# A change to a kernel

A Trainium2 kernel in Tile. Each change is traced through the code before it is run; then its result is given, and at the end why.

## The inputs

From the reference program:

~~~python
D_MODEL = 1024
BATCH = 1
SEQ = 1024
DEPTH = 1
ATT_HEADS = 16
ATT_KV_HEADS = 4
ATT_GROUP = ATT_HEADS // ATT_KV_HEADS
ATT_HEAD_DIM = 64
WINDOW = 128
DN_HEADS = 8
DN_HEAD_DIM = 128
CONV_K = 4
CHUNK = 64
D_FF = 4 * D_MODEL
ATT_Q_W = ATT_HEADS * ATT_HEAD_DIM
ATT_KV_W = ATT_KV_HEADS * ATT_HEAD_DIM
DN_W = DN_HEADS * DN_HEAD_DIM
IN_SPLITS = (ATT_Q_W, ATT_KV_W, ATT_KV_W, DN_W, DN_W, DN_W, DN_W, DN_HEADS, DN_HEADS, D_MODEL, D_MODEL)
D_IN = ATT_Q_W + 2 * ATT_KV_W + 4 * DN_W + 2 * DN_HEADS + 2 * D_MODEL
ALPHA = (2 * DEPTH) ** 0.25
BETA_INIT = (8 * DEPTH) ** -0.25
LN_EPS = 1e-5
RMS_EPS = 1e-6
ADA_SCALE = 0.2
kernel_name = "hybrid_swa_sink_gdn_parallel_deepnorm_adaln"
_drawn_inputs = setup_inputs
def setup_inputs(seed: int = 0) -> dict:
    key = jax.random.key(seed)
    ks = jax.random.split(key, 24)
    nrm = jax.random.normal
    L, D = DEPTH, D_MODEL
    dt = jnp.exp(jax.random.uniform(ks[8], (L, DN_HEADS), minval=np.log(1e-3), maxval=np.log(1e-1)))
    return {
        "x": nrm(ks[0], (BATCH, SEQ, D), jnp.float32),
        "c": nrm(ks[1], (BATCH, D), jnp.float32),
        "w_ada": nrm(ks[2], (L, D, 6 * D), jnp.float32) * (ADA_SCALE * D ** -0.5),
        "b_ada": nrm(ks[3], (L, 6 * D), jnp.float32) * 0.01,
        "w_in": nrm(ks[4], (L, D, D_IN), jnp.float32) * D ** -0.5,
        "conv_w": nrm(ks[5], (L, CONV_K, 3 * DN_W), jnp.float32) * CONV_K ** -0.5,
        "a_log": jnp.log(jax.random.uniform(ks[6], (L, DN_HEADS), minval=1.0, maxval=16.0)),
        "dt_bias": dt + jnp.log(-jnp.expm1(-dt)),
        "sinks": nrm(ks[7], (L, ATT_HEADS), jnp.float32),
        "dn_norm_w": 1.0 + 0.02 * nrm(ks[9], (L, DN_HEAD_DIM), jnp.float32),
        "w_oa": nrm(ks[10], (L, ATT_Q_W, D), jnp.float32) * ATT_Q_W ** -0.5,
        "w_ob": nrm(ks[11], (L, DN_W, D), jnp.float32) * DN_W ** -0.5,
        "w_out": nrm(ks[12], (L, D, D), jnp.float32) * (BETA_INIT * D ** -0.5),
        "ln1_g": 1.0 + 0.02 * nrm(ks[13], (L, D), jnp.float32),
        "ln1_b": 0.02 * nrm(ks[14], (L, D), jnp.float32),
        "w_ff1": nrm(ks[15], (L, D, D_FF), jnp.float32) * D ** -0.5,
        "b_ff1": 0.02 * nrm(ks[16], (L, D_FF), jnp.float32),
        "w_ff2": nrm(ks[17], (L, D_FF, D), jnp.float32) * (BETA_INIT * D_FF ** -0.5),
        "b_ff2": 0.02 * nrm(ks[18], (L, D), jnp.float32),
        "ln2_g": 1.0 + 0.02 * nrm(ks[19], (L, D), jnp.float32),
        "ln2_b": 0.02 * nrm(ks[20], (L, D), jnp.float32),
    }
def setup_inputs(seed=0):
    import zlib
    import numpy as np
    out = dict(_drawn_inputs(seed))
    spreads = {}
    factors = {'b_ada': 4.918,
     'sinks': 200.0,
     'dn_norm_w': 24.949,
     'ln1_b': 2.77,
     'b_ff1': 4.669,
     'b_ff2': 4.067,
     'ln2_g': 22.849,
     'ln2_b': 23.695,
     'w_oa': 4.531,
     'ln1_g': 2.677}
    for name, (base, spread) in spreads.items():
        noise = np.random.default_rng([zlib.crc32(name.encode()), seed]).standard_normal(out[name].shape)
        drawn = base * np.exp(spread * noise) if base else spread * noise
        out[name] = __import__('jax').numpy.asarray(drawn.astype(out[name].dtype))
    for name, factor in factors.items():
        out[name] = (out[name] * factor).astype(out[name].dtype)
    return out
~~~

## The kernel

This version passes the check below. Parts that the changes do not touch are left out, as marked.

~~~python
import heapq
from contextlib import ExitStack
import concourse.bass as bass
import concourse.tile as tile
from concourse import mybir
from concourse._compat import with_exitstack
from concourse.masks import make_identity
F32 = mybir.dt.float32
F32R = mybir.dt.float32r
BF16 = mybir.dt.bfloat16
AF = mybir.ActivationFunctionType
ALU = mybir.AluOpType
AX = mybir.AxisListType
PSUM = bass.MemoryType.PSUM
DRAM = bass.MemoryType.DRAM
P = 128
D = 1024
S = 1024
KT = D // P
NT = S // P
HALF = 512
D_FF = 4096
ALPHA = 2.0 ** 0.25
LN_EPS = 1e-5
RMS_EPS = 1e-6
NEG = -1e30
C_QA, C_KA, C_VA, C_DQ, C_DK, C_DV, C_Z, C_B, C_GA, C_GB = (
    0, 1024, 1280, 1536, 2560, 3584, 4608, 5632, 5648, 6672)
@with_exitstack
def hybrid_layer_kernel(ctx: ExitStack, tc: tile.TileContext,
# ... lines 31 to 40 left out
    V, A, G, T = nc.vector, nc.scalar, nc.gpsimd, nc.tensor
    const = ctx.enter_context(tc.tile_pool(name="const", bufs=1))
    wp = ctx.enter_context(tc.tile_pool(name="wp", bufs=4))
    big = ctx.enter_context(tc.tile_pool(name="big", bufs=1))
    ps = ctx.enter_context(tc.tile_pool(name="ps", bufs=2, space=PSUM))
    dram = ctx.enter_context(tc.tile_pool(name="dram", bufs=1, space=DRAM))
    def psum(tag, bufs, name=None):
        return ps.tile([P, HALF], F32, tag=tag, bufs=bufs, name=name or tag)
    def mm_tile():
        return psum("mm", 3)
    def bc(ap, shape):
        return ap.to_broadcast(shape)
    attn_d = dram.tile([KT, P, S], F32, name="attn_d")
    ta_d = dram.tile([KT, P, S], F32, name="ta_d")
    ga_d = dram.tile([KT, P, S], F32, name="ga_d")
    gb_d = dram.tile([KT, P, S], F32, name="gb_d")
    og_d = dram.tile([KT, P, S], F32, name="og_d")
    kt_d = dram.tile([8, P, S], F32, name="kt_d")
    kd_d = dram.tile([8, P, S], F32, name="kd_d")
    e_d = dram.tile([8, P, S], F32, name="e_d")
    re_d = dram.tile([8, P, S], F32, name="re_d")
    md_d = dram.tile([8, 2, NT, 64, 64], F32, name="md_d")
    l21_d = dram.tile([8, 64, NT, 64], F32, name="l21_d")
    tt_d = dram.tile([8, 2, NT, 64, 64], F32, name="tt_d")
    t_d = dram.tile([8, 2, NT, 64, 64], F32, name="t_d")
    r_d = dram.tile([NT, P, D], F32, name="r_d")
    gt_d = dram.tile([2, D], F32, name="gt_d")
    res_d = dram.tile([NT, P, D], F32, name="res_d")
    ident = const.tile([P, P], F32, name="ident")
    make_identity(nc, ident)
    ones = const.tile([P, P], F32, name="ones")
    V.memset(ones, 1.0)
    tri = const.tile([P, P], F32, name="tri")
    G.affine_select(out=tri, in_=ones, pattern=[[1, P]], compare_op=ALU.is_ge, fill=0.0,
                    base=0, channel_multiplier=-1)
    sgt = const.tile([P, P], F32, name="sgt")
    G.affine_select(out=sgt, in_=ones, pattern=[[-1, P]], compare_op=ALU.is_gt, fill=0.0,
                    base=0, channel_multiplier=1)
    amask = const.tile([P, 2 * P], F32, name="amask")
# ... lines 80 to 84 left out
    eps_ln = const.tile([P, 1], F32, name="eps_ln")
    V.memset(eps_ln, LN_EPS)
    eps_rms = const.tile([P, 1], F32, name="eps_rms")
    V.memset(eps_rms, RMS_EPS)
    eps_q = const.tile([P, 1], F32, name="eps_q")
    V.memset(eps_q, RMS_EPS * P * RMS_EPS)
    c_col = const.tile([P, KT], F32, name="c_col")
    nc.sync.dma_start(out=c_col, in_=c.rearrange("(k p) -> p k", p=P))
    rows_a = wp.tile([P, P], F32, tag="wl", name="rows_a")
    rows_b = wp.tile([P, P], F32, tag="wl", name="rows_b")
# ... lines 95 to 97 left out
    for src, n in ((b_ada, 48), (ln1_g, KT), (ln1_b, KT), (b_ff1, D_FF // P), (dn_norm_w, 1)):
# ... lines 99 to 101 left out
    cols = const.tile([P, P], F32, name="cols")
    convc = const.tile([P, P], F32, name="convc")
    for dst, src in ((cols, rows_a), (convc, rows_b)):
        t = psum("a", 2)
        T.transpose(t[:, 0:P], src, ident)
        V.tensor_copy(out=dst, in_=t[:, 0:P])
# ... lines 108 to 110 left out
    sinkc = const.tile([P, 16], F32, name="sinkc")
    nc.gpsimd.dma_start(out=sinkc, in_=sinks[None, :].partition_broadcast(P))
    dtb = const.tile([P, 8], F32, name="dtb")
    nc.gpsimd.dma_start(out=dtb, in_=dt_bias[None, :].partition_broadcast(P))
    alog = const.tile([P, 8], F32, name="alog")
    nc.gpsimd.dma_start(out=alog, in_=a_log[None, :].partition_broadcast(P))
    A.activation(out=c_col, in_=c_col, func=AF.Silu)
    def split(hi, lo, src):
        A.activation(out=hi, in_=src, func=AF.Copy)
        V.tensor_tensor(out=lo, in0=src, in1=hi.bitcast(F32), op=ALU.subtract)
    def load_raw(src, shape, spare):
        raw = wp.tile(shape, F32, tag="wr", name="wr", bufs=2)
        nc.sync.dma_start(out=raw, in_=src)
        return raw, shape, spare
    def parts_of(raw, shape, spare):
        if spare is None:
            return wp.tile(shape, F32R, tag="wh", name="wh"), wp.tile(shape, F32R, tag="wl", name="wl")
        return (big2.tile(shape, F32R, tag=f"h{spare}", name="swh"),
                big2.tile(shape, F32R, tag=f"l{spare}", name="swl"))
    def in_cols(w, col):
        return (w[:, col:col + P].rearrange("(k p) c -> p k c", p=P), [P, KT, P], None)
    Q = 256
    CH, NL = 2, 6
    NF = D_FF // P
    NC = (NF - NL) // CH
# ... lines 136 to 157 left out
    def ff2_rows(f, spare=None):
        return (w_ff2[f * P:(f + 1) * P, :], [P, D], spare)
# ... lines 160 to 167 left out
    AHEAD = 2
    def next_w(n=1):
        while len(ready) < n + AHEAD and (raws or wseq):
            if not raws:
                if wseq[0][2] is not None and len(ready) >= n:
                    break
                raws.append(load_raw(*wseq.pop(0)))
            r = raws.pop(0)
            hi, lo = parts_of(*r)
            split(hi, lo, r[0])
            ready.append((hi, lo))
        return [ready.pop(0) for _ in range(n)]
    def fm_unit(xh, xl):
        wh, wl = next_w()[0]
        res = []
        for half in range(2):
            sl = slice(half * HALF, (half + 1) * HALF)
            t = mm_tile()
            for k in range(KT):
                T.matmul(t, lhsT=wh[:, k, :], rhs=xh[k][:, sl], start=k == 0, stop=False)
                T.matmul(t, lhsT=wh[:, k, :], rhs=xl[k][:, sl], start=False, stop=False)
                T.matmul(t, lhsT=wl[:, k, :], rhs=xh[k][:, sl], start=False, stop=k == KT - 1)
            res.append(t)
        return res
    halves = [slice(0, HALF), slice(HALF, 2 * HALF)]
    events, count, order = [], [0], [0]
    def at(p, f, *args):
        order[0] += 1
        heapq.heappush(events, (p, order[0], f, args))
    def after(n, f, *args):
        at(count[0] + n, f, *args)
    def run_events(p):
        while events and events[0][0] <= p:
            _, _, f, args = heapq.heappop(events)
            f(*args)
    def drain_events():
        while events:
            count[0] = max(count[0], events[0][0])
            run_events(count[0])
    def stream_w():
        while len(raws) < 2 and wseq:
            raws.append(load_raw(*wseq.pop(0)))
        hi, lo = ready.pop(0)
        def part(hl, raw, p):
            split(hl[0][:, p], hl[1][:, p], raw[:, p])
        def start():
            if raws:
                r = raws.pop(0)
                hl = parts_of(*r)
                ready.append(hl)
                m = r[1][1] // 2
                for i in range(2):
                    after(16 * i, part, hl, r[0], slice(m * i, m * i + m))
        after(16, start)
        return hi, lo
    def stream_unit(xh, xl, done, interleave=False):
        wh, wl = stream_w()
        ts = [None, None]
        def step(half, k):
            sl = halves[half]
            if k == 0:
                ts[half] = mm_tile()
            for m in range(3):
                w, xx = ((wh, xh), (wh, xl), (wl, xh))[m]
                run_events(count[0])
                T.matmul(ts[half], lhsT=w[:, k, :], rhs=xx[k][:, sl], start=k == 0 and m == 0,
                         stop=k == KT - 1 and m == 2)
                count[0] += 1
        if interleave:
            for k in range(KT):
                for half in range(2):
                    step(half, k)
            for half in range(2):
                after(1, done, half, ts[half])
        else:
            for half in range(2):
                for k in range(KT):
                    step(half, k)
                after(1, done, half, ts[half])
    def ada_cols(pool, dst, lo, n, tag, plus, rows):
        ts = []
        for kh in range(2):
            t = wp.tile([P, 4, n], F32, tag=tag, name="adaw")
            nc.sync.dma_start(out=t, in_=w_ada[kh * 512:(kh + 1) * 512, lo:lo + n].rearrange("(k p) c -> p k c", p=P))
            ts.append(t)
        m = n // P
        if rows:
# ... lines 255 to 257 left out
            acc = pool.tile([1, n], F32, tag="adarow", name="adarow", bufs=2)
            A.activation(out=acc, in_=t[0:1, 0:n], func=AF.Copy)
        else:
            acc = pool.tile([P, n], F32, tag="adaacc", name="adaacc", bufs=2)
# ... lines 262 to 272 left out
        V.tensor_tensor(out=dst, in0=t[:, 0:m], in1=bada[:, lo // P:lo // P + m], op=ALU.add)
        if plus:
            V.tensor_scalar(out=dst, in0=dst, scalar1=1.0, scalar2=None, op0=ALU.add)
    sh2 = const.tile([P, KT], F32, name="sh2")
    sc2 = const.tile([P, KT], F32, name="sc2")
    sh1 = const.tile([P, KT], F32, name="sh1")
    sc1 = const.tile([P, KT], F32, name="sc1")
    uh = [big.tile([P, S], F32R, tag=f"h{k}", name=f"uh{k}") for k in range(KT)]
    ul = [big.tile([P, S], F32R, tag=f"l{k}", name=f"ul{k}") for k in range(KT)]
    gp_pool = tc.tile_pool(name="gp", bufs=2, side="right")
    gpool = gp_pool.__enter__()
    vhl_pool = tc.tile_pool(name="vhl", bufs=1, side="right")
    vp = vhl_pool.__enter__()
    vhl = vp.tile([P, NT, 4, P], F32R, name="vhl")
    pv_pool = tc.tile_pool(name="pv", bufs=1, side="right")
    pv = pv_pool.__enter__()
    NV = 272
    wvh = pv.tile([P, KT, NV], F32R, name="wvh")
    wvl = pv.tile([P, KT, NV], F32R, name="wvl")
    with tc.tile_pool(name="p0", bufs=1, side="right") as p0:
        wz = p0.tile([P, HALF], BF16, name="wz")
# ... lines 294 to 298 left out
        for kh in range(2):
            wv = p0.tile([P, 4, NV], F32, tag=f"wv{kh}", name="wv")
# ... lines 301 to 310 left out
        for t2 in range(NT // 2):
            tok2 = slice(2 * t2 * P, (2 * t2 + 2) * P)
            xts = []
            for i in range(2):
                xt = p0.tile([P, D], F32, tag="xin", name="xin", bufs=4)
                nc.sync.dma_start(out=xt, in_=x[(2 * t2 + i) * P:(2 * t2 + i + 1) * P, :])
                xts.append(xt)
            for q in range(4):
# ... lines 319 to 323 left out
                for j in range(2):
                    k = 2 * q + j
                    src = tp[:, 2 * j * P:(2 * j + 2) * P]
                    tm = p0.tile([P, 2 * P], F32, tag="utm", name="utm", bufs=4)
# ... lines 328 to 335 left out
    def small(name):
        return const.tile([P, NT, 8], F32, name=name)
# ... lines 338 to 340 left out
    def flat(t):
        return t.rearrange("p n h -> p (n h)")
    with tc.tile_pool(name="pa", bufs=2, side="right") as pa:
        if True:
            ba = pv.tile([P, NT, 16], F32, name="ba")
# ... lines 346 to 357 left out
            def tmp(name):
                return pv.tile([P, NT, 8], F32, name=name)
            A.activation(out=beta, in_=ba[:, :, 0:8], func=AF.Sigmoid)
            xs, y, r, z2, pl = (tmp(n) for n in ("xs", "y", "r", "z2", "pl"))
            ea = pv.tile([P, 8], F32, name="ea")
# ... lines 363 to 389 left out
            sel = pv.tile([64, 8, P], F32R, name="sel")
            selc = pv.tile([64, 8], F32, name="selc")
            V.tensor_tensor(out=selc, in0=ident[0:64, 0:8], in1=ident[0:64, 32:40], op=ALU.add)
            V.tensor_copy(out=sel, in_=bc(selc[:, :, None], [64, 8, P]))
            gT = pv.tile([64, S], F32R, name="gT")
            zer = pv.tile([64, 1], F32, name="zer")
# ... lines 396 to 404 left out
            def decays(h):
                re = pa.tile([P, S], F32, tag="re", name="re", bufs=1)
                e = pa.tile([P, S], F32, tag="e", name="e")
                dl = pa.tile([P, NT, P], F32, tag="dl", name="dl", bufs=1)
# ... lines 409 to 424 left out
        def conv(pool, pst, wi, dst, bufs):
            pad = pool.tile([P, S + 4], F32, tag="pad", name="pad", bufs=bufs)
            V.memset(pad[:, 0:3], 0.0)
            for half in range(2):
                A.activation(out=pad[:, 3 + half * HALF:3 + (half + 1) * HALF], in_=pst[half], func=AF.Copy)
                A.activation(out=dst[:, halves[half]], in_=pst[half], func=AF.Copy, scale=convw[:, 3, wi:wi + 1])
            for j in (2, 1, 0):
                V.scalar_tensor_tensor(out=dst, in0=pad[:, j:j + S], scalar=convw[:, j, wi:wi + 1], in1=dst,
                                       op0=ALU.mult, op1=ALU.add)
            A.activation(out=dst, in_=dst, func=AF.Silu)
        for h in range(8):
            kT = pa.tile([P, S], F32, tag="kT", name="kT")
# ... lines 437 to 439 left out
            junk = pa.tile([P, P], F32, tag="junk", name="junk")
# ... lines 441 to 455 left out
            kd = pa.tile([P, S], F32, tag="kd", name="kd", bufs=1)
            mt = pa.tile([P, NT, P], F32, tag="mt", name="mt", bufs=1)
            for half in range(2):
                V.tensor_tensor(out=kd[:, halves[half]].rearrange("p (n c) -> p n c", n=4),
                                in0=tps[half].rearrange("p (n c) -> p n c", n=4),
                                in1=bc(kdc[:, 4 * half:4 * half + 4, h:h + 1], [P, 4, P]), op=ALU.mult)
# ... lines 462 to 473 left out
            for b in range(2):
                r = slice(64 * b, 64 * b + 64)
                nc.gpsimd.dma_start(out=md_d[h, b].rearrange("n s c -> s n c"), in_=mt[r, :, r])
            nc.gpsimd.dma_start(out=l21_d[h], in_=mt[0:64, :, 64:128])
# ... lines 478 to 482 left out
    psol_pool = tc.tile_pool(name="psol", bufs=1)
    so = psol_pool.__enter__()
    pb_pool = tc.tile_pool(name="pb", bufs=2, side="right")
    pb = pb_pool.__enter__()
    M = so.tile([P, 64, 64], F32, name="M")
    Mf = M.rearrange("p s c -> p (s c)")
    nc.gpsimd.dma_start(out=Mf, in_=md_d.rearrange("h b n s c -> (h b n) (s c)"))
    def solve_init():
        V.memset(Mf[:, 0:4096:65], 1.0)
    def solve_step(s):
        w = 63 - s
        t = so.tile([P, 1024], F32, tag="st", name="stt", bufs=1)
        tv = t[:, 0:s * w].rearrange("p (a b) -> p a b", a=s)
        V.tensor_tensor(out=tv, in0=bc(M[:, 0:s, s:s + 1], [P, s, w]),
                        in1=bc(M[:, s:s + 1, s + 1:64], [P, s, w]), op=ALU.mult)
        V.tensor_tensor(out=M[:, 0:s, s + 1:64], in0=M[:, 0:s, s + 1:64], in1=tv, op=ALU.add)
    def solve_store():
        nc.gpsimd.dma_start(out=tt_d.rearrange("h b n s c -> (h b n) (s c)"), in_=Mf)
    def solve_store_t(q):
        t = so.tile([P, 16, 64], F32, tag="st", name="tc", bufs=1)
        V.tensor_copy(out=t, in_=M[:, :, 16 * q:16 * q + 16].rearrange("p s c -> p c s"))
        nc.gpsimd.dma_start(out=t_d.rearrange("h b n c s -> (h b n) (c s)")[:, q * 1024:(q + 1) * 1024],
                            in_=t.rearrange("p c s -> p (c s)"))
    SOL0, SOL1 = 60, 1130
    cost = [s * (63 - s) + 80 for s in range(1, 63)]
    at(SOL0, solve_init)
    acc_c = 0
    for s in range(1, 63):
        at(SOL0 + (SOL1 - SOL0) * acc_c // sum(cost), solve_step, s)
        acc_c += cost[s - 1]
    at(SOL1, solve_store)
    for q in range(4):
        at(SOL1 + 6 + 8 * q, solve_store_t, q)
    kks, qss, kraw = {}, {}, {}
    def k_done(u):
        t = pb.tile([P, S], F32, tag="ks", name="ks", bufs=1)
        kraw[u] = t
        def done(half, pt):
            A.activation(out=t[:, halves[half]], in_=pt, func=AF.Copy)
        return done
    def k_parts(u, i):
        t = kraw[u]
        hh = pb.tile([P, S], F32R, tag=f"khh{i}", name="khh", bufs=1)
        ll = pb.tile([P, S], F32R, tag=f"kll{i}", name="kll", bufs=1)
        r = slice(64 * i, 64 * i + 64)
        o = slice(64 - 64 * i, 128 - 64 * i)
        def part(sl):
            A.activation(out=hh[r, sl], in_=t[r, sl], func=AF.Copy)
            V.tensor_tensor(out=ll[r, sl], in0=t[r, sl], in1=hh[r, sl].bitcast(F32), op=ALU.subtract)
            A.activation(out=hh[o, sl], in_=t[r, sl], func=AF.Copy)
            V.tensor_copy(out=ll[o, sl], in_=ll[r, sl].bitcast(F32))
        for half in range(2):
            after(7 * half, part, halves[half])
        kks[2 * u + i] = (hh, ll)
    def q_done(j):
        qs = [pb.tile([P, S], F32R, tag=f"qs{i}", name="qs") for i in range(2)]
        qss[j] = qs
        def done(half, pt):
            sl = halves[half]
            for i in range(2):
                r = slice(64 * i, 64 * i + 64)
                o = slice(64 - 64 * i, 128 - 64 * i)
                A.activation(out=qs[i][r, sl], in_=pt[r], func=AF.Copy, scale=0.125)
                V.scalar_tensor_tensor(out=qs[i][o, sl], in0=pt[r], scalar=0.125,
                                       in1=qs[i][r, sl].bitcast(F32), op0=ALU.mult, op1=ALU.subtract)
        return done
    def gate_done(i):
        t = gpool.tile([P, S], F32, tag="gate", name="gate")
        def done(half, pt):
            A.activation(out=t[:, halves[half]], in_=pt, func=AF.Copy)
            if half == 1:
                nc.sync.dma_start(out=(ga_d if i < KT else gb_d)[i % KT], in_=t)
        return done
    att = {}
    def att_scores(s):
        j, n = s // 8, s % 8
        hh, ll = kks[j // 2]
        qs = qss[j]
        lo = max(n - 1, 0) * P
        W = (n + 1) * P - lo
        mo = 2 * P - W
        sc = psum("a", 2)
        sm = pb.tile([P, 2, 2 * P], F32, tag="sm", name="sm")
        st = pb.tile([P, 12], F32, tag="stat", name="stat")
        for i in range(2):
            o = sc[:, i * 2 * P:i * 2 * P + W]
            T.matmul(o, lhsT=qs[i][:, n * P:(n + 1) * P], rhs=hh[:, lo:lo + W], start=True, stop=False)
            T.matmul(o, lhsT=qs[i][:, n * P:(n + 1) * P], rhs=ll[:, lo:lo + W], start=False, stop=True)
        def top():
            for i in range(2):
                V.tensor_tensor_reduce(out=sm[:, i, 0:W], in0=sc[:, i * 2 * P:i * 2 * P + W],
                                       in1=amask[:, mo:mo + W], scale=1.0,
                                       scalar=sinkc[:, 2 * j + i:2 * j + i + 1], op0=ALU.add, op1=ALU.max,
                                       accum_out=st[:, i:i + 1])
            V.tensor_scalar(out=st[:, 2:4], in0=st[:, 0:2], scalar1=-1.0, scalar2=None, op0=ALU.mult)
            V.tensor_tensor(out=st[:, 4:6], in0=sinkc[:, 2 * j:2 * j + 2], in1=st[:, 0:2], op=ALU.subtract)
        def expo():
            for i in range(2):
                A.activation(out=sm[:, i, 0:W], in_=sm[:, i, 0:W], func=AF.Exp, bias=st[:, 2 + i:3 + i],
                             accum_out=st[:, 6 + i:7 + i])
            A.activation(out=st[:, 4:6], in_=st[:, 4:6], func=AF.Exp)
        def inv():
            V.tensor_tensor(out=st[:, 8:10], in0=st[:, 6:8], in1=st[:, 4:6], op=ALU.add)
            V.reciprocal(out=st[:, 10:12], in_=st[:, 8:10])
        def scale():
            for i in range(2):
                A.activation(out=sm[:, i, 0:W], in_=sm[:, i, 0:W], func=AF.Copy, scale=st[:, 10 + i:11 + i])
        after(5, top)
        after(12, expo)
        after(19, inv)
        after(22, scale)
        att[s] = sm, W // P
    def att_turn(s):
        sm, nb = att.pop(s)
        tp = psum("b", 2)
        for b in range(nb):
            for i in range(2):
                T.transpose(tp[:, (2 * b + i) * P:(2 * b + i + 1) * P], sm[:, i, b * P:(b + 1) * P], ident)
        F = nb * 2 * P
        ph = pb.tile([P, HALF], F32R, tag="ph", name="ph")
        pl_ = pb.tile([P, HALF], F32R, tag="pl", name="pl")
        def parts():
            A.activation(out=ph[:, 0:F], in_=tp[:, 0:F], func=AF.Copy)
            after(6, low)
        def low():
            V.tensor_tensor(out=pl_[:, 0:F], in0=tp[:, 0:F], in1=ph[:, 0:F].bitcast(F32), op=ALU.subtract)
        after(6, parts)
        att[s] = ph, pl_, nb
    def att_values(s):
# ... lines 612 to 618 left out
        bot = pb.tile([64, 256], F32, tag="bot", name="bot")
        def top():
            A.activation(out=bot, in_=av[64:128, 0:256], func=AF.Copy)
            after(4, join)
        def join():
            if n % 2 == 0:
                att["at"] = pb.tile([P, 2 * P], F32, tag="at", name="at")
            o = att["at"]
            for i in range(2):
                V.tensor_tensor(out=o[64 * i:64 * i + 64, (n % 2) * P:(n % 2 + 1) * P],
                                in0=av[0:64, i * P:(i + 1) * P], in1=bot[:, i * P:(i + 1) * P], op=ALU.add)
            if n % 2 == 1:
                nc.gpsimd.dma_start(out=attn_d[j, :, (n - 1) * P:(n + 1) * P], in_=o)
        after(5, top)
    def slot(s):
        return SLOT0 + SLOT * s
# ... lines 635 to 646 left out
    pce_pool = tc.tile_pool(name="pce", bufs=1)
# ... lines 648 to 650 left out
    def open_pc():
        nonlocal pc, pc_pool
        pb_pool.__exit__(None, None, None)
        vhl_pool.__exit__(None, None, None)
        pc_pool = tc.tile_pool(name="pc", bufs=2, side="right")
        pc = pc_pool.__enter__()
        for i in range(2):
            TTs.append(pc.tile([P, NT, P], F32, name=f"TT{i}", bufs=1))
            V.memset(TTs[i][64:128, :, 0:64], 0.0)
    OPEN = slot(63) + VAL + 15
    at(OPEN, open_pc)
    def big4(tag, dtype=F32, shape=None, bufs=2):
        return pc.tile(shape or [P, S], dtype, tag=tag, name=tag, bufs=bufs)
    def conv_done(pool, wi, dst):
        pads = []
        def done(half, pt):
            sl = halves[half]
            if half == 0:
                pads.append(pool.tile([P, S + 4], F32, tag="pad", name="pad", bufs=1))
                V.memset(pads[0][:, 0:3], 0.0)
            pad = pads[0]
            A.activation(out=pad[:, 3 + half * HALF:3 + (half + 1) * HALF], in_=pt, func=AF.Copy)
            A.activation(out=dst[:, sl], in_=pt, func=AF.Copy, scale=convw[:, 3, wi:wi + 1])
            def tap(j):
                V.scalar_tensor_tensor(out=dst[:, sl], in0=pad[:, j + half * HALF:j + (half + 1) * HALF],
                                       scalar=convw[:, j, wi:wi + 1], in1=dst[:, sl], op0=ALU.mult, op1=ALU.add)
            for j in range(3):
                after(4 + 3 * j, tap, 2 - j)
            after(13, lambda: A.activation(out=dst[:, sl], in_=dst[:, sl], func=AF.Silu))
        return done
    heads = [dict() for _ in range(8)]
    def chunk(n):
        return slice(n * P, (n + 1) * P)
    def hd_load(h):
        d = heads[h]
        d["kT"], d["kd"], d["E"], d["Re"] = big4("kT"), big4("kd"), big4("E"), big4("Re", bufs=1)
        TT = d["TT"] = TTs[h % 2]
# ... lines 688 to 697 left out
        for t, src in (("kT", kt_d), ("E", e_d), ("Re", re_d), ("kd", kd_d)):
            nc.sync.dma_start(out=d[t], in_=src[h])
        d["ssq"] = pc.tile([P, NT], F32, tag="ssq", name="ssq")
        d["sso"] = pc.tile([P, NT], F32, tag="sso", name="sso")
        d["vr"], d["o"] = big4("vr"), big4("o")
    def hd_z(h):
        d = heads[h]
        Z = d["Z"] = big4("Z", shape=[P, 4, 64], bufs=1)
        zp = psum("b", 2)
        for n in range(NT):
            r, o = slice(64 * (n % 2), 64 * (n % 2) + 64), slice(64 - 64 * (n % 2), 128 - 64 * (n % 2))
            m = n // 2
            T.matmul(zp[o, m * 64:(m + 1) * 64], lhsT=d["L21"][r, m, :], rhs=d["T1"][r, m, :], start=True, stop=True)
        after(2, lambda: A.activation(out=Z.rearrange("p n s -> p (n s)"), in_=zp[:, 0:256], func=AF.Copy))
    def hd_x(h):
        d = heads[h]
        TT, Z = d["TT"], d["Z"]
# ... lines 715 to 720 left out
        def put():
            for i in range(2):
                A.activation(out=TT[0:64, i::2, 64:128],
                             in_=xp[64 * i:64 * i + 64, 0:256].rearrange("p (n c) -> p n c", n=4), func=AF.Copy)
        after(2, put)
    def junk():
        return pc.tile([P, P], F32, tag="junk", name="junk")
    def hd_qturn(h, half):
        d = heads[h]
        tp = psum("b", 2)
        for j in range(4):
            T.transpose(tp[:, chunk(j)], d["qT"][:, chunk(4 * half + j)], ident)
        def sq(j):
            n = 4 * half + j
            A.activation(out=junk(), in_=tp[:, chunk(j)], func=AF.Square, accum_out=d["ssq"][:, n:n + 1])
        for j in range(4):
            after(2 + j, sq, j)
    def hd_kq(h, half):
        d = heads[h]
        kq = psum("b", 2)
        for j in range(4):
            cs = chunk(4 * half + j)
            T.matmul(kq[:, chunk(j)], lhsT=d["kT"][:, cs], rhs=d["qT"][:, cs], start=True, stop=True)
        def low(j):
            n = 4 * half + j
            V.scalar_tensor_tensor(out=d["E"][:, chunk(n)], in0=kq[:, chunk(j)], scalar=rk[:, n, h:h + 1],
                                   in1=d["E"][:, chunk(n)], op0=ALU.mult, op1=ALU.mult)
        def dec():
            sl = halves[half]
            V.tensor_tensor(out=d["qT"][:, sl], in0=d["qT"][:, sl], in1=d["Re"][:, sl], op=ALU.mult)
# ... lines 751 to 753 left out
    def hd_vturn(h, half):
        d = heads[h]
        tp = psum("b", 2)
        for j in range(4):
            T.transpose(tp[:, chunk(j)], d["vT"][:, chunk(4 * half + j)], ident)
        def put(j):
            n = 4 * half + j
            V.tensor_scalar(out=d["vr"][:, chunk(n)], in0=tp[:, chunk(j)], scalar1=irk[:, n, h:h + 1], scalar2=None,
                            op0=ALU.mult)
        for j in range(4):
            after(2 + j, put, j)
    def hd_a(h, n):
        d = heads[h]
        if n:
            kS = psum("a", 2)
            T.matmul(kS[:, 0:P], lhsT=d["kT"][:, chunk(n)], rhs=d["St"], start=True, stop=True)
            rhs = d["rhs"] = pc.tile([P, P], F32, tag="rhs", name="rhs")
            after(1, lambda: V.scalar_tensor_tensor(out=rhs, in0=kS[:, 0:P], scalar=negegc[:, n, h:h + 1],
                                                    in1=d["vr"][:, chunk(n)], op0=ALU.mult, op1=ALU.add))
        else:
            d["rhs"] = d["vr"][:, chunk(0)]
    def hd_b(h, n):
        d = heads[h]
        Wp = psum("a", 2)
        T.matmul(Wp[:, 0:P], lhsT=d["TT"][:, n, :], rhs=d["rhs"], start=True, stop=True)
        vn = d["vn"] = pc.tile([P, P], F32, tag="vn", name="vn")
        after(1, lambda: A.activation(out=vn, in_=Wp[:, 0:P], func=AF.Copy, scale=brk[:, n, h:h + 1]))
    def hd_c(h, n):
# ... lines 782 to 784 left out
        if n < NT - 1:
            sp = psum("a", 2)
            T.matmul(sp[:, 0:P], lhsT=d["kd"][:, cs], rhs=vn, start=True, stop=True)
            S2 = d["St"] = pc.tile([P, P], F32, tag="St", name="St")
            def state():
                if n:
                    V.scalar_tensor_tensor(out=S2, in0=S1, scalar=last[:, n, h:h + 1], in1=sp[:, 0:P],
                                           op0=ALU.mult, op1=ALU.add)
                else:
                    V.tensor_copy(out=S2, in_=sp[:, 0:P])
# ... lines 795 to 799 left out
        def put():
            A.activation(out=junk(), in_=op_[:, 0:P], func=AF.Square, accum_out=d["sso"][:, n:n + 1])
            V.tensor_copy(out=d["o"][:, cs], in_=op_[:, 0:P])
        after(4, put)
    def hd_norm(h):
        d = heads[h]
        fs = pc.tile([P, NT], F32, tag="fs", name="fs")
        V.tensor_scalar(out=fs, in0=d["ssq"], scalar1=RMS_EPS * P * P, scalar2=None, op0=ALU.mult)
        V.tensor_tensor(out=fs, in0=fs, in1=d["sso"], op=ALU.add)
        A.activation(out=fs, in_=fs, func=AF.Sqrt, scale=1.0 / P, bias=eps_q)
        def sc(n):
            if n == 0:
                V.reciprocal(out=fs, in_=fs)
            V.tensor_scalar(out=d["o"][:, chunk(n)], in0=d["o"][:, chunk(n)], scalar1=fs[:, n:n + 1], scalar2=None,
                            op0=ALU.mult)
        for n in range(NT):
            after(11 + n, sc, n)
    def hd_out(h, half):
        d = heads[h]
        tp = psum("b", 2)
        for j in range(4):
            T.transpose(tp[:, chunk(j)], d["o"][:, chunk(4 * half + j)], ident)
        def put():
            V.scalar_tensor_tensor(out=d["sz"][:, halves[half]], in0=tp, scalar=normw, in1=d["sz"][:, halves[half]],
                                   op0=ALU.mult, op1=ALU.mult)
            if half == 1:
                nc.gpsimd.dma_start(out=og_d[h], in_=d["sz"])
        after(2, put)
    def sz_done(h):
        def done(half, pt):
            if half == 0:
                heads[h]["sz"] = big4("sz")
            A.activation(out=heads[h]["sz"][:, halves[half]], in_=pt, func=AF.Silu)
        return done
    HOP = 6
    for h in range(8):
        b = Q0 + 144 * h
        at(max(b, OPEN + 1), hd_load, h)
        for half in range(2):
# ... lines 839 to 843 left out
        R = b + 140
# ... lines 845 to 850 left out
        at(R + 3 * HOP * NT + 24, hd_out, h, 1)
    ah, al, araw = [None] * KT, [None] * KT, [None] * KT
    def attn_load(k):
        ga, re = (gpool, "gate", 2), (pc, "Re", 1)
        pool, tag, n = (ga, ga, re, (pce, "pad", 1), (pce, "vT", 1), ga, ga, re)[k]
        araw[k] = pool.tile([P, S], F32, tag=tag, name="ar", bufs=n)
        nc.sync.dma_start(out=araw[k], in_=attn_d[k])
    def attn_split(k):
        ah[k] = big.tile([P, S], F32R, tag=f"h{k}", name="ah")
        al[k] = big.tile([P, S], F32R, tag=f"l{k}", name="al")
        for half in range(2):
            split(ah[k][:, halves[half]], al[k][:, halves[half]], araw[k][:, halves[half]])
    for h in range(8):
        heads[h]["qT"] = pce.tile([P, S], F32, tag="qT", name="qT", bufs=2)
        stream_unit(uh, ul, conv_done(pce, h, heads[h]["qT"]))
        heads[h]["vT"] = pce.tile([P, S], F32, tag="vT", name="vT")
# ... lines 867 to 873 left out
    def ada_load(f, kq):
        lo = (2, 5, 3, 4)[f // 2] * D + (f % 2) * HALF
        w2 = p2.tile([P, 2, HALF], F32, tag="adaq", name="adaq", bufs=3)
        nc.sync.dma_start(out=w2, in_=w_ada[kq * 256:(kq + 1) * 256, lo:lo + HALF]
                          .rearrange("(k p) c -> p k c", p=P))
        if kq == 0:
            accs[f] = p2.tile([P, HALF], F32, tag="adaacc", name="adaacc", bufs=3)
        for j in range(2):
            after(18 + 4 * j, ada_add, accs[f], w2[:, j, :], 2 * kq + j)
        if kq == 3:
            after(30, ada_part, f, accs[f])
    def ada_add(acc, w, k):
        if k == 0:
            V.tensor_scalar(out=acc, in0=w, scalar1=c_col[:, 0:1], scalar2=None, op0=ALU.mult)
        else:
            V.scalar_tensor_tensor(out=acc, in0=w, scalar=c_col[:, k:k + 1], in1=acc, op0=ALU.mult, op1=ALU.add)
    def ada_part(f, acc):
        sec, half = (2, 5, 3, 4)[f // 2], f % 2
        lo = sec * D + half * HALF
        t = psum("a", 2)
        if sec in (2, 5):
            b = p2.tile([1, HALF], F32, tag="adab", name="adab", bufs=1)
            nc.gpsimd.dma_start(out=b, in_=b_ada[None, lo:lo + HALF])
            T.matmul(t[0:1, :], lhsT=ones[:, 0:1], rhs=acc, start=True, stop=True)
            V.scalar_tensor_tensor(out=b, in0=t[0:1, :], scalar=1.0, in1=b, op0=ALU.add, op1=ALU.add)
            nc.gpsimd.dma_start(out=gt_d[f // 2:f // 2 + 1, halves[half]], in_=b)
        else:
            dst = (sh2 if sec == 3 else sc2)[:, 4 * half:4 * half + 4]
            for j in range(4):
                T.matmul(t[:, j:j + 1], lhsT=acc[:, j * P:(j + 1) * P], rhs=ones[:, 0:1], start=True, stop=True)
            V.tensor_tensor(out=dst, in0=t[:, 0:4], in1=bada[:, lo // P:lo // P + 4], op=ALU.add)
            if sec == 4:
                V.tensor_scalar(out=dst, in0=dst, scalar1=1.0, scalar2=None, op0=ALU.add)
# ... lines 907 to 910 left out
    def ya_done(f):
        t = gpool.tile([P, S], F32, tag="gate", name="ga")
        nc.gpsimd.dma_start(out=t, in_=ga_d[f])
        after(20, lambda: A.activation(out=t, in_=t, func=AF.Sigmoid))
        def done(half, pt):
            V.tensor_tensor(out=t[:, halves[half]], in0=pt, in1=t[:, halves[half]], op=ALU.mult)
            if half == 1:
                nc.gpsimd.dma_start(out=ta_d[f], in_=t)
        return done
    YA = Q0 + 48 * 24
    CLOSE = R + 3 * HOP * NT + 30
    oh, ol = [None] * KT, [None] * KT
    def og_load(k):
        raw = p2.tile([P, S], F32, tag="adaq", name="or", bufs=3)
        nc.sync.dma_start(out=raw, in_=og_d[k])
        oh[k] = big2.tile([P, S], F32R, tag=f"h{k}", name=f"oh{k}")
        ol[k] = big2.tile([P, S], F32R, tag=f"l{k}", name=f"ol{k}")
        for half in range(2):
            after(18 + 4 * half, lambda s: split(oh[k][:, s], ol[k][:, s], raw[:, s]), halves[half])
    def open_p2():
        nonlocal big2, p2, p2_pool
        pc_pool.__exit__(None, None, None)
        pce_pool.__exit__(None, None, None)
        big2 = ctx.enter_context(tc.tile_pool(name="big2", bufs=1))
        p2_pool = tc.tile_pool(name="p2", bufs=2, side="right")
        p2 = p2_pool.__enter__()
        uses = []
        for i in range(32):
            if i < KT:
                uses.append((og_load, i))
            uses.append((ada_load, i // 4, i % 4))
        for i, u in enumerate(uses):
            after(2 + 13 * i, *u)
    big2 = p2 = p2_pool = None
    at(CLOSE, open_p2)
    for f in range(KT):
        stream_unit(ah, al, ya_done(f), interleave=f == 0)
    mh, ml = [None] * KT, [None] * KT
    def yb_done(f):
        sg = gpool.tile([P, S], F32, tag="gate", name="sg")
        nc.gpsimd.dma_start(out=sg, in_=gb_d[f])
        after(16, lambda: A.activation(out=sg, in_=sg, func=AF.Sigmoid))
        ta = p2.tile([P, S], F32, tag="ta", name="ta", bufs=1)
        nc.gpsimd.dma_start(out=ta, in_=ta_d[f])
        mh[f] = big.tile([P, S], F32R, tag=f"h{f}", name="mh")
        ml[f] = big.tile([P, S], F32R, tag=f"l{f}", name="ml")
        def done(half, pt):
            sl = halves[half]
            V.tensor_tensor(out=sg[:, sl], in0=pt, in1=sg[:, sl], op=ALU.mult)
            V.tensor_tensor(out=sg[:, sl], in0=sg[:, sl], in1=ta[:, sl], op=ALU.add)
            split(mh[f][:, sl], ml[f][:, sl], sg[:, sl])
        return done
    for f in range(KT):
        stream_unit(oh, ol, yb_done(f))
    drain_events()
    manual.__exit__(None, None, None)
    p2_pool.__exit__(None, None, None)
    gp_pool.__exit__(None, None, None)
    def stats(r, st):
        for half in range(2):
            V.bn_stats(out=st[:, 6 * half:6 * half + 6], in_=r[:, halves[half]])
        V.bn_aggr(out=st[:, 12:14], in_=st[:, 0:12])
        A.activation(out=st[:, 14:15], in_=st[:, 13:14], func=AF.Sqrt, bias=eps_ln)
        V.reciprocal(out=st[:, 15:16], in_=st[:, 14:15])
    def row(dst, src):
        nc.gpsimd.dma_start(out=dst, in_=src[None, :].partition_broadcast(P))
    u2h = [big2.tile([P, S], F32R, tag=f"h{k}", name=f"u2h{k}") for k in range(KT)]
    u2l = [big2.tile([P, S], F32R, tag=f"l{k}", name=f"u2l{k}") for k in range(KT)]
    with tc.tile_pool(name="pe", bufs=2, side="right") as pe:
        gt1 = pe.tile([P, D], F32, name="gt1", bufs=1)
        row(gt1, gt_d[0])
        rs = []
        for q in range(4):
            qs_ = slice(q * Q, (q + 1) * Q)
            wt = next_w(2)
            for t in range(NT):
                tok = slice(t * P, (t + 1) * P)
                xq = pe.tile([P, Q], F32, tag="xq", name="xq", bufs=4)
                nc.sync.dma_start(out=xq, in_=x[tok, qs_])
                pt = mm_tile()
                for k in range(KT):
                    wh, wl = wt[k // 4]
                    T.matmul(pt[:, 0:Q], lhsT=mh[k][:, tok], rhs=wh[:, k % 4, :], start=k == 0, stop=False)
                    T.matmul(pt[:, 0:Q], lhsT=mh[k][:, tok], rhs=wl[:, k % 4, :], start=False, stop=False)
                    T.matmul(pt[:, 0:Q], lhsT=ml[k][:, tok], rhs=wh[:, k % 4, :], start=False, stop=k == KT - 1)
                if q < 3:
                    r = pe.tile([P, Q], F32, tag="rq", name="rq")
                    rq = r
                else:
                    r = pe.tile([P, D], F32, tag="r", name="r", bufs=4)
# ... lines 1001 to 1007 left out
                st = pe.tile([P, 16], F32, tag="st", name="st")
                stats(r, st)
                V.tensor_scalar(out=r, in0=r, scalar1=st[:, 12:13], scalar2=st[:, 15:16],
                                op0=ALU.subtract, op1=ALU.mult)
                nc.gpsimd.dma_start(out=res_d[t], in_=r)
                rs.append(r)
# ... lines 1014 to 1016 left out
                for kp in range(4):
# ... lines 1018 to 1023 left out
                    for j in range(2):
                        k = 2 * kp + j
                        src = tp[:, 2 * j * P:(2 * j + 2) * P]
                        tm = pe.tile([P, 2 * P], F32, tag="tm", name="tm", bufs=2)
# ... lines 1028 to 1032 left out
    with tc.tile_pool(name="pf", bufs=2, side="right") as pf:
        acc = [big.tile([P, D], F32, tag=f"h{t}", name="acc") for t in range(NT)]
        def ff1(f):
            pst = fm_unit(u2h, u2l)
            hh = pf.tile([P, S], F32R, tag="hh", name="hh", bufs=6)
            hl = big.tile([P, S], F32R, tag=f"l{f % 6}", name="hl")
            for half in range(2):
                sl = halves[half]
                t = pf.tile([P, HALF], F32, tag="ft", name="ft")
                A.activation(out=t, in_=pst[half], func=AF.Relu, bias=bf1[:, f:f + 1])
                A.activation(out=hh[:, sl], in_=t, func=AF.Square)
                V.tensor_tensor(out=t, in0=t, in1=t, op=ALU.mult)
                V.tensor_tensor(out=hl[:, sl], in0=t, in1=hh[:, sl].bitcast(F32), op=ALU.subtract)
            return hh, hl
        def ff2(fs, hs, first=False, last=False):
            ws = next_w(len(fs))
            n = len(fs)
            for t in range(NT):
                tok = slice(t * P, (t + 1) * P)
                pts = []
                for half in range(2):
# ... lines 1054 to 1066 left out
                    else:
                        tm = pf.tile([P, HALF], F32, tag="ft", name="fe")
                        V.tensor_tensor(out=tm, in0=pt, in1=gt2[:, sl], op=ALU.mult)
                        V.tensor_tensor(out=a, in0=a, in1=tm, op=ALU.add)
                if last:
                    r = acc[t]
                    st = pf.tile([P, 16], F32, tag="st", name="st")
# ... lines 1074 to 1082 left out
        G2 = big.tile([P, D], F32, tag="l6", name="G2")
        B2 = big.tile([P, D], F32, tag="l7", name="B2")
        row(G2, gt_d[1])
        row(B2, b_ff2)
        V.tensor_tensor(out=G2, in0=G2, in1=B2, op=ALU.mult)
        row(B2, ln1_b)
        V.scalar_tensor_tensor(out=B2, in0=B2, scalar=ALPHA, in1=G2, op0=ALU.mult, op1=ALU.add)
        row(G2, ln1_g)
        V.tensor_scalar(out=G2, in0=G2, scalar1=ALPHA, scalar2=None, op0=ALU.mult)
        def residual(t):
            r = pf.tile([P, D], F32, tag="hh", name="rr", bufs=6)
            nc.gpsimd.dma_start(out=r, in_=res_d[t])
            V.tensor_tensor(out=r, in0=r, in1=G2, op=ALU.mult)
            V.tensor_tensor(out=r, in0=r, in1=B2, op=ALU.add)
            nc.gpsimd.dma_start(out=res_d[t], in_=r)
# ... lines 1098 to 1107 left out
        gt2 = big.tile([P, D], F32, tag="l6", name="gt2")
        row(gt2, gt_d[1])
        for t in range(NT):
            res = big.tile([P, D], F32, tag="l7", name="res")
# ... lines 1112 to 1114 left out
        g2row = big2.tile([P, D], F32, tag="h0", name="g2row")
        b2row = big2.tile([P, D], F32, tag="h1", name="b2row")
# ... lines 1117 to 1120 left out
_INS = ["x", "c", "w_ada", "b_ada", "w_in", "conv_w", "a_log", "dt_bias", "sinks", "dn_norm_w",
        "w_oa", "w_ob", "w_out", "ln1_g", "ln1_b", "w_ff1", "b_ff1", "w_ff2", "b_ff2", "ln2_g", "ln2_b"]
_OUTS = [((1, 1024, 1024), "float32")]
def kernel(**inputs):
# ... lines 1125 to 1131 left out
    for name in _INS:
        a = _np.ascontiguousarray(inputs[name])
        arrays[f"in_{name}_dram"] = a
        args.append(nc.dram_tensor(f"in_{name}_dram", a.shape, _mybir.dt.from_np(a.dtype), kind="ExternalInput").ap())
    for i, (shape, dtype) in enumerate(_OUTS):
        dt = _mybir.dt.from_np(_np.dtype(dtype))
        args.append(nc.dram_tensor(f"out_{i}_dram", shape, dt, kind="ExternalOutput").ap())
# ... lines 1139 to 1144 left out
~~~

## The check

Each version is built for the chip and then run in the instruction-level simulator with its race detector on. The run must end, and the outputs must be finite and agree with the reference within bounds. A version can fail by a data race, a semaphore race, a deadlock, NaN or inf, wrong values, a read of memory that it has not written, or a refusal by the build. The simulator fills memory that was never written with NaN and refuses most reads of bytes that still belong to an earlier tile. Tile gives a tile its slot at its first write; tiles of one tag take their slots in the order in which the code first writes them, while other ready work may be reordered; a deadlock over slots is found when the kernel is built.

## Change 1, to the kernel above

~~~diff
--- before.py
+++ after.py
@@ -204,12 +204,15 @@
         while events:
             count[0] = max(count[0], events[0][0])
             run_events(count[0])
+    def split_s(hi, lo, src, lag=6):
+        A.activation(out=hi, in_=src, func=AF.Copy)
+        after(lag, lambda: V.tensor_tensor(out=lo, in0=src, in1=hi.bitcast(F32), op=ALU.subtract))
     def stream_w():
         while len(raws) < 2 and wseq:
             raws.append(load_raw(*wseq.pop(0)))
         hi, lo = ready.pop(0)
         def part(hl, raw, p):
-            split(hl[0][:, p], hl[1][:, p], raw[:, p])
+            split_s(hl[0][:, p], hl[1][:, p], raw[:, p])
         def start():
             if raws:
                 r = raws.pop(0)
@@ -495,7 +498,7 @@
         tv = t[:, 0:s * w].rearrange("p (a b) -> p a b", a=s)
         V.tensor_tensor(out=tv, in0=bc(M[:, 0:s, s:s + 1], [P, s, w]),
                         in1=bc(M[:, s:s + 1, s + 1:64], [P, s, w]), op=ALU.mult)
-        V.tensor_tensor(out=M[:, 0:s, s + 1:64], in0=M[:, 0:s, s + 1:64], in1=tv, op=ALU.add)
+        after(3, lambda: V.tensor_tensor(out=M[:, 0:s, s + 1:64], in0=M[:, 0:s, s + 1:64], in1=tv, op=ALU.add))
     def solve_store():
         nc.gpsimd.dma_start(out=tt_d.rearrange("h b n s c -> (h b n) (s c)"), in_=Mf)
     def solve_store_t(q):
@@ -528,8 +531,10 @@
         o = slice(64 - 64 * i, 128 - 64 * i)
         def part(sl):
             A.activation(out=hh[r, sl], in_=t[r, sl], func=AF.Copy)
+            A.activation(out=hh[o, sl], in_=t[r, sl], func=AF.Copy)
+            after(6, low, sl)
+        def low(sl):
             V.tensor_tensor(out=ll[r, sl], in0=t[r, sl], in1=hh[r, sl].bitcast(F32), op=ALU.subtract)
-            A.activation(out=hh[o, sl], in_=t[r, sl], func=AF.Copy)
             V.tensor_copy(out=ll[o, sl], in_=ll[r, sl].bitcast(F32))
         for half in range(2):
             after(7 * half, part, halves[half])
@@ -538,13 +543,15 @@
         qs = [pb.tile([P, S], F32R, tag=f"qs{i}", name="qs") for i in range(2)]
         qss[j] = qs
         def done(half, pt):
-            sl = halves[half]
             for i in range(2):
                 r = slice(64 * i, 64 * i + 64)
-                o = slice(64 - 64 * i, 128 - 64 * i)
-                A.activation(out=qs[i][r, sl], in_=pt[r], func=AF.Copy, scale=0.125)
-                V.scalar_tensor_tensor(out=qs[i][o, sl], in0=pt[r], scalar=0.125,
-                                       in1=qs[i][r, sl].bitcast(F32), op0=ALU.mult, op1=ALU.subtract)
+                A.activation(out=qs[i][r, halves[half]], in_=pt[r], func=AF.Copy, scale=0.125)
+                after(5 + 3 * i, low, i, halves[half], pt)
+        def low(i, sl, pt):
+            r = slice(64 * i, 64 * i + 64)
+            o = slice(64 - 64 * i, 128 - 64 * i)
+            V.scalar_tensor_tensor(out=qs[i][o, sl], in0=pt[r], scalar=0.125,
+                                   in1=qs[i][r, sl].bitcast(F32), op0=ALU.mult, op1=ALU.subtract)
         return done
     def gate_done(i):
         t = gpool.tile([P, S], F32, tag="gate", name="gate")
@@ -859,7 +866,7 @@
         ah[k] = big.tile([P, S], F32R, tag=f"h{k}", name="ah")
         al[k] = big.tile([P, S], F32R, tag=f"l{k}", name="al")
         for half in range(2):
-            split(ah[k][:, halves[half]], al[k][:, halves[half]], araw[k][:, halves[half]])
+            split_s(ah[k][:, halves[half]], al[k][:, halves[half]], araw[k][:, halves[half]], 3)
     for h in range(8):
         heads[h]["qT"] = pce.tile([P, S], F32, tag="qT", name="qT", bufs=2)
         stream_unit(uh, ul, conv_done(pce, h, heads[h]["qT"]))
@@ -926,7 +933,7 @@
         oh[k] = big2.tile([P, S], F32R, tag=f"h{k}", name=f"oh{k}")
         ol[k] = big2.tile([P, S], F32R, tag=f"l{k}", name=f"ol{k}")
         for half in range(2):
-            after(18 + 4 * half, lambda s: split(oh[k][:, s], ol[k][:, s], raw[:, s]), halves[half])
+            after(18 + 4 * half, lambda s: split_s(oh[k][:, s], ol[k][:, s], raw[:, s]), halves[half])
     def open_p2():
         nonlocal big2, p2, p2_pool
         pc_pool.__exit__(None, None, None)
@@ -958,7 +965,7 @@
             sl = halves[half]
             V.tensor_tensor(out=sg[:, sl], in0=pt, in1=sg[:, sl], op=ALU.mult)
             V.tensor_tensor(out=sg[:, sl], in0=sg[:, sl], in1=ta[:, sl], op=ALU.add)
-            split(mh[f][:, sl], ml[f][:, sl], sg[:, sl])
+            after(7, split_s, mh[f][:, sl], ml[f][:, sl], sg[:, sl])
         return done
     for f in range(KT):
         stream_unit(oh, ol, yb_done(f))
~~~

### Trace

1. The hunks, in order.
   - `split_s` is new: the activation writes `hi` at once, and the subtract is queued by `after(lag, ...)`. `part` in `stream_w` uses it with lag 6 (tags "wr", "wh", "wl").
   - `solve_step`: the add into `M` moves three counts later. It reads `tv`, a view of a tile with tag "st", bufs=1, in `so`.
   - `k_parts`: both copies into `hh` come first, and the two writes of `ll` follow six counts later (tags khh, kll, ks).
   - `q_done`: the low part is queued 5 and 8 counts after the high part, and holds PSUM tile `pt` (tag "mm", bufs 3).
   - `attn_split`: `split_s` with lag 3. `og_load`: `split_s` with lag 6.
   - `yb_done`: the split runs 7 counts later, with its low part 6 after that.

2. `stream_w`. For a unit starting at count c, `start` runs at c+16, the parts at c+16 and c+32, and the lows at c+22 and c+38. Can the next unit read `lo` before it is written, or a new raw be loaded into a slot still to be read? A unit is 2 halves x 8 k x 3 = 48 matmuls, so the next `stream_w` comes at c+48. Both lows are issued before then, so the raw's last reader precedes the next `load_raw`. The lambda's `lo`, `src` and `hi` are parameters of that call and are not rebound. Closed.

3. `solve_step`. The step positions are `SOL0 + (SOL1 - SOL0) * acc_c // sum(cost)`, with SOL1 - SOL0 = 1070.
   - The sum of s(63-s) for s = 1..62 is 63*1953 - 81375 = 41664. Adding 62*80 = 4960 gives 46624.
   - s=1: at 60. Its cost is 62+80 = 142.
   - s=2: 1070*142 = 151940, and 151940 // 46624 = 3, so at 63. Its cost is 122+80 = 202.
   - s=3: 1070*344 = 368080, and // 46624 = 7, so at 67.
   - A middle step, s=31: cost 992+80 = 1072, a spacing of about 24 counts.
   - s=61: acc is 46624-142-202 = 46280, giving 1062, at 1122. s=62: acc 46482 gives 1066, at 1126. The store is at 1130.

4. Where does the delayed add land? `after(3, ...)` pushes it at count+3. With step 1 run at count 60, its add goes to 63, and step 2 is at 63 too. Which is popped first? The heap key is `(p, order[0], f, args)`. Step 2 was pushed by the `at` loop before any matmul ran the events, so its order number is lower than that of an add pushed while step 1 executes. Step 2 is therefore popped first. `run_events(count[0])` is called before every matmul with a count that grows by one; if count 60 were somehow skipped, the add would only land later. The code order is thus multiply 1, multiply 2, add 1.

5. What does that order mean for data? Add 1 writes `M[:, 0:1, 2:64]`. Multiply 2 reads `M[:, 0:2, 2:3]`, which contains row 0, column 2. In code order multiply 2 now reads the old value, and add 1 is a later write of the same bytes. Tile therefore records a write-after-read edge: add 1 waits for multiply 2. Taken alone, that would give a wrong inverse with finite values.

6. What does it mean for slots? Each call makes `t = so.tile([P, 1024], F32, tag="st", name="stt", bufs=1)`.
   - Step 1's multiply is the first write of its tile and takes the only slot.
   - Step 2's multiply is the first write of the next tile of that tag, so it needs step 1's tile to be released.
   - Release depends on all accessors of step 1's tile. One of them is add 1, which reads `in1=tv`.
   - So multiply 2 waits for add 1 by the slot, while add 1 waits for multiply 2 by the bytes of `M`.

7. Can reordering break this? Running add 1 early would satisfy the slot but violate the write-after-read edge; running multiply 2 early has no slot. If Vector order is kept as written, multiply 2 also stands in front of add 1 on one in-order queue. Neither can go first, so this is a cycle on every schedule, found as the kernel is built.

8. Does the same collision occur elsewhere in the solve? Add 2 is at 66 and step 3 at 67. Add 61 is at 1125 and step 62 at 1126. Add 62 is at 1129 and the store at 1130. The init at 60 has an order number below step 1's. Only the first pair, spaced 3, collides; the next narrowest spacing is 4.

9. `k_parts`. The copies to `hh[r]` and `hh[o]` read `t[r]`, as before. `low` writes `ll[r]` and then copies it to `ll[o]`, so each half is written before its own read. `low` is resolved when `part` runs, after its definition. Where the calls are placed is left out, so their distance from the first `att_scores` cannot be formed.

10. `q_done`. Half 0 ends at 24, `done` runs near 25, and the lows near 30 and 33. The slot of a "mm" tile returns three tiles later, 72 counts after its first matmul, so all reads come first. The operands are passed as arguments, and the instruction still has one PSUM tensor input, which the Trainium skill's PSUM page allows for VectorE.

11. `og_load`. The splits run at 18 and 22 after the load, with lows at 24 and 28. Tag "adaq" has three slots and loads are 13 counts apart, so reuse is 39 later. `raw` is local to each call. Closed.

12. `yb_done`. Half 1 ends near 49, the split is near 56 and the low near 62. `sg` has two "gate" slots, and its reuse comes at 96. `drain_events` flushes the last low before `mh` and `ml` are read. The call sites of `attn_split` are left out, so its lag of 3 is not settled here.

13. Weighing. The decisive fault is the pair multiply 2 and add 1 at count 63: slot "st" with bufs=1 against the overlap in `M`. It is certain on every schedule and met while the kernel is built, before the stale value of step 5 could reach an output. The unseen placements of `k_parts` and `attn_split` rank below it. The forecast is a deadlock over the "st" slot.

Verdict before the run: it deadlocks (chance of passing: 4 in 100).

### Result

The version deadlocked.

~~~text
DeadlockException: Deadlock detected!
Tile wr_2247 (needed by I-2248, InstDMACopy from kernel.py::123) is waiting for a slot of tag 'wr' (without tag= or offset=, a tile's tag is its name) of pool 'wp' (bufs=2); all of that tag's slots are held by wr_2083, wr_2144.
Tile stt_2174 (needed by I-2175, InstTensorTensor from kernel.py::499) is waiting for a slot of tag 'st' of pool 'psol' (bufs=1); all of that tag's slots are held by stt_2169.
If the tiles on a line above must be live at the same time, raise bufs= for their tag or give some of them another tag.
  line 1146, in kernel: with _tile.TileContext(nc) as tc:
~~~

## Trying a fix

Step 6 found this: stt_2174, first written by I-2175 at line 499, is multiply 2, and stt_2169 is step 1's tile, held for add 1. Likely wr_2247 only queues behind it, since the Vector subtracts freeing wr_2083 follow. Each add must precede the next multiply.

~~~diff
--- before.py
+++ after.py
@@ -499,5 +499,5 @@
         V.tensor_tensor(out=tv, in0=bc(M[:, 0:s, s:s + 1], [P, s, w]),
                         in1=bc(M[:, s:s + 1, s + 1:64], [P, s, w]), op=ALU.mult)
-        after(3, lambda: V.tensor_tensor(out=M[:, 0:s, s + 1:64], in0=M[:, 0:s, s + 1:64], in1=tv, op=ALU.add))
+        after(2, lambda: V.tensor_tensor(out=M[:, 0:s, s + 1:64], in0=M[:, 0:s, s + 1:64], in1=tv, op=ALU.add))
     def solve_store():
         nc.gpsimd.dma_start(out=tt_d.rearrange("h b n s c -> (h b n) (s c)"), in_=Mf)
~~~

Add 1 lands at 62 and multiply 2 at 63, so the code has multiply, add, multiply. The narrowest spacing is 3, so every later pair keeps that order, and add 62 at 1128 precedes the store at 1130. The slot and the bytes of M then agree, and the wr loads should follow. The remaining risk is in the left-out placements of k_parts, q_done and attn_split, whose low parts now come later and could be read unwritten. Chance of passing: 86 in 100.

The patched version passed the check.

The run confirms that one count less removes the deadlock. It also bears out the marked guess about the "wr" line, since that code was untouched. The patch cures the fault and adds no order beyond what the solve needs; it gives up one count of each add's distance from its multiply. The doubt about left-out placements was not borne out, though no hunk was tested alone, and the patched version was not run on a chip.

## Why change 1 failed

A deferred add has to be written before the next multiply, for the bytes of `M` and for the single "st" slot. Release after the last accessor is Tile's rule; the heap decides the written order. A lag below the narrowest spacing of 3 keeps that order, with no tie to resolve. Before the change, the passing kernel wrote each add directly after its multiply, inside one event.

On a chip. The build stops while the instructions are being ordered, so no program exists and nothing reaches a chip.

The trace in hindsight. Steps 3 to 6 decided it: the tie at 63, the order number, the overlap in row 0, column 2, and the single "st" slot. Recounted, the sum 46624, the positions 60, 63, 67, 1122 and 1126, and the spacing of 4 as the next narrowest all hold. The message confirms the "st" wait, though it prints neither the step numbers nor the overlap in `M`. Steps 9 and 12 left the placements of `k_parts` and `attn_split` open, resting on left-out lines; the patched version leaves both as changed and passed, which settles those doubts for this check. The trace did not foresee the "wr" wait that the message lists too.

To carry over. When part of a step is deferred through an event heap and its tile's tag has one buffer, compute the smallest gap between successive steps and resolve ties by the order number: where the next step's first write of that tag reads what the deferred part has to write, as multiply 2 reads what add 1 writes in `M`, the deferred part must be written before it. A lag smaller than the smallest gap ensures that; a lag equal to it does so only where the deferred part has the lower order number, which it does not have here, since the steps were all pushed first. More buffers would lift the slot wait but not mend the order: the next step would still read the stale value.
